# A change to a kernel

A Trainium2 kernel in raw Bass. Each change is traced through the code before it is run; then its result is given, and at the end why.

## The inputs

From the reference program:

~~~python
D_MODEL = 1024
BATCH = 1
SEQ = 1024
DEPTH = 1
CTX_LEN = 256
GRID_W = 64
D_MIX = D_MODEL
HEAD_DIM = 64
D_ATTN = D_MIX // 2
N_Q_HEADS = D_ATTN // HEAD_DIM
N_KV_HEADS = 2
Q_PER_KV = N_Q_HEADS // N_KV_HEADS
D_KV = N_KV_HEADS * HEAD_DIM
D_LRU = D_MIX - D_ATTN
LRU_BLOCKS = 8
LRU_BLOCK = D_LRU // LRU_BLOCKS
CONV_W = 4
CONV_PAD_LEFT = 2
RG_C = 8.0
ROPE_THETA = 10000.0
ROPE_FREQS = HEAD_DIM // 4
Q_BLOCK = 128
D_IN = D_ATTN + 2 * D_KV + 2 * D_LRU
PEER_HEADS = 8
PEER_NKEYS = 128
PEER_N = PEER_NKEYS * PEER_NKEYS
PEER_DKEY = 256
PEER_TOPK = 16
PEER_CHUNK = 128
N_MOD = 6
EPS = 1e-6
kernel_name = "hybrid_rglru_gqa_peer_prefix_dit"
_drawn_inputs = setup_inputs
def setup_inputs(seed: int = 0) -> dict:
    key = jax.random.key(seed)
    ks = jax.random.split(key, 26)
    f32 = jnp.float32
    def nrm(k, shape, scale):
        return jax.random.normal(k, shape, f32) * scale
    def gain(k, n):
        return 1.0 + 0.02 * jax.random.normal(k, (DEPTH, n), f32)
    a0 = jax.random.uniform(ks[25], (DEPTH, 2, D_LRU), f32, 0.9, 0.999)
    rg_lambda = jnp.log(a0) - jnp.log1p(-a0)
    return {
        "x": nrm(ks[0], (BATCH, SEQ, D_MODEL), 1.0),
        "c": nrm(ks[1], (BATCH, D_MODEL), 1.0),
        "ctx": nrm(ks[2], (BATCH, CTX_LEN, D_MODEL), 1.0),
        "c_ctx": nrm(ks[3], (D_MODEL,), 1.0),
        "w_mod": nrm(ks[4], (DEPTH, D_MODEL, N_MOD * D_MODEL), 0.5 * D_MODEL ** -0.5),
        "b_mod": nrm(ks[5], (DEPTH, N_MOD * D_MODEL), 0.01),
        "g_pre_mix": gain(ks[6], D_MODEL),
        "g_post_mix": gain(ks[7], D_MODEL),
        "g_pre_ffn": gain(ks[8], D_MODEL),
        "g_post_ffn": gain(ks[9], D_MODEL),
        "w_in": nrm(ks[10], (DEPTH, D_MODEL, D_IN), D_MODEL ** -0.5),
        "q_norm_g": gain(ks[11], HEAD_DIM),
        "k_norm_g": gain(ks[12], HEAD_DIM),
        "conv_w": nrm(ks[13], (DEPTH, CONV_W, D_LRU), CONV_W ** -0.5),
        "conv_b": nrm(ks[14], (DEPTH, D_LRU), 0.01),
        "rg_wa": nrm(ks[15], (DEPTH, 2, LRU_BLOCKS, LRU_BLOCK, LRU_BLOCK), LRU_BLOCK ** -0.5),
        "rg_ba": nrm(ks[16], (DEPTH, 2, D_LRU), 0.01),
        "rg_wi": nrm(ks[17], (DEPTH, 2, LRU_BLOCKS, LRU_BLOCK, LRU_BLOCK), LRU_BLOCK ** -0.5),
        "rg_bi": nrm(ks[18], (DEPTH, 2, D_LRU), 0.01),
        "rg_lambda": rg_lambda,
        "w_out": nrm(ks[19], (DEPTH, D_MIX, D_MODEL), D_MIX ** -0.5),
        "peer_wq": nrm(ks[20], (DEPTH, D_MODEL, PEER_HEADS * PEER_DKEY), D_MODEL ** -0.5),
        "peer_subkeys": nrm(ks[21], (DEPTH, PEER_HEADS, 2, PEER_NKEYS, PEER_DKEY // 2), (PEER_DKEY // 2) ** -0.5),
        "peer_u": nrm(ks[22], (DEPTH, PEER_N, D_MODEL), D_MODEL ** -0.5),
        "peer_v": nrm(ks[23], (DEPTH, PEER_N, D_MODEL), D_MODEL ** -0.5),
    }
def setup_inputs(seed=0):
    import zlib
    import numpy as np
    out = dict(_drawn_inputs(seed))
    spreads = {}
    factors = {'g_post_ffn': 8.0, 'q_norm_g': 8.0, 'k_norm_g': 8.0, 'rg_ba': 8.0, 'rg_bi': 6.926}
    for name, (base, spread) in spreads.items():
        noise = np.random.default_rng([zlib.crc32(name.encode()), seed]).standard_normal(out[name].shape)
        drawn = base * np.exp(spread * noise) if base else spread * noise
        out[name] = __import__('jax').numpy.asarray(drawn.astype(out[name].dtype))
    for name, factor in factors.items():
        out[name] = (out[name] * factor).astype(out[name].dtype)
    return out
~~~

## The kernel

This version passes the check below. Parts that the changes do not touch are left out, as marked.

~~~python
from contextlib import ExitStack
import numpy as np
import concourse.bass as bass
from concourse import mybir
ALU = mybir.AluOpType
ACT = mybir.ActivationFunctionType
AX = mybir.AxisListType.X
F32 = mybir.dt.float32
U32 = mybir.dt.uint32
P = 128
D = 1024
KT = D // P
SEQ, CTX = 1024, 256
GRID_W = 64
NX, NC_ = SEQ // P, CTX // P
NTOK = NX + NC_
HD = 64
NQ, NKV = 8, 2
D_ATTN = NQ * HD
D_KV = NKV * HD
D_LRU = 512
LF = D_LRU // P
D_IN = D_ATTN + 2 * D_KV + 2 * D_LRU
QKV = D_ATTN + 2 * D_KV
CONV_W, PADL = 4, 2
GAP = 3
XLW = PADL + CTX + GAP + SEQ + 1
LW = CTX + GAP + SEQ
RG_C = 8.0
KEYS = CTX + SEQ
PH, NK, DK = 8, 128, 128
TOPK = 16
SLOTS = PH * TOPK
RING = 8
DIAGS = 4
EPS = 1e-6
NEG = -3.0e38
GELU_C, GELU_K = 0.044715, 0.7978845608028654
ATT_T = 3 * NQ
FRONT = (("out", 0), ("out", 1), ("hxT", 0), ("q", 0), ("q", 1), ("qT", 0), ("s", 0))
LATER = (("q", 2, 2), ("q", 3, 10), ("qT", 1, 18), ("s", 1, 44))
PER_HEAD = 10
MIX_AT, XM_AT, HXT_AT, QT_AT, SIM_AT = 97, 101, 107, (120, SLOTS + 20), (124, SLOTS + 46)
TOP_AT = (SLOTS + 4, SLOTS + 49)
TOP_EVERY = 8
HEAD_START = 6
V_VEC = [j for j in range(SLOTS) if j % 2 == 1]
V_PE = [j for j in range(SLOTS) if j not in V_VEC]
RANK = {j: i for part in (V_VEC, V_PE) for i, j in enumerate(part)}
assert len(V_PE) % DIAGS == 0
PAIR_STEPS = 31
CHUNK_STEPS = 185
class Chain:
    def __init__(self, eng, sem):
        self.eng, self.sem, self.base, self.k = eng, sem, 0, 0
    def step(self, ins):
        self.k += 1
        return ins.then_inc(self.sem, 1)
    def sync(self):
        self.eng.wait_ge(self.sem, self.base + self.k)
    def link(self, ins):
        self.step(ins)
        self.sync()
    def link_alone(self, ins, passed):
        self.link(ins)
        self.eng.sem_inc(passed, 1)
    def enter(self, i, per):
        self.start = self.base + self.k
        self.per = per
        self.base, self.k = self.start + i * per, 0
    def leave(self, count):
        assert self.k == self.per, (self.k, self.per)
        self.base, self.k = self.start + count * self.per, 0
def layer(nc, t):
    with ExitStack() as ctx:
        def sb(name, shape, dt=F32):
            return ctx.enter_context(nc.sbuf_tensor(name, shape, dt))
        def sem(name):
            return ctx.enter_context(nc.semaphore(name))
# ... lines 80 to 98 left out
        ARENA = 25680
        arena = sb("arena", [P, ARENA])
        at = [0]
        def view(n, *dims):
            assert at[0] + n <= ARENA, at[0] + n
            a = arena[:, at[0]:at[0] + n]
            at[0] += n
            if dims:
                names = "abcd"[:len(dims)]
                a = a.rearrange("p (%s) -> p %s" % (" ".join(names), " ".join(names)),
                                **dict(zip(names, dims)))
            return a
# ... lines 111 to 119 left out
        XL = view(LF * XLW, LF, XLW)
        Z = view(LF * SEQ, LF, SEQ)
# ... lines 122 to 150 left out
        att = view(4 * P, 4, P)
        xm_new, xm_cur, hx_new, hx_cur = (view(D) for _ in range(4))
        mix = view(D)
        hxT = view(KT * P, KT, P)
        sc = view(8 * NK, 8, NK)
        diag = view(DIAGS * P, DIAGS, P)
        ff = hxT.rearrange("p t n -> p (t n)")
        act_, gx, wt, gate, top = (view(SLOTS) for _ in range(5))
        idxf = gx
        vacc = hx_cur
        cand = view(TOPK * TOPK)
        cnd2 = view(TOPK * TOPK)
# ... lines 163 to 170 left out
        posu = sb("posu", [P, PH, TOPK], U32)
        idx_new = sb("idx_new", [P, SLOTS], U32)
        idx_u = sb("idx_u", [P, SLOTS], U32)
        idx_v = sb("idx_v", [P, SLOTS], U32)
        psum = ctx.enter_context(nc.psum_tensor("psum", [P, 8 * 512], F32))
        def bank(b, n=1):
            return psum[:, 512 * b:512 * (b + n)]
        q_scr = nc.dram_tensor("q_scr", (NX, P, 4 * P), F32, kind="Internal").ap()
        l_scr = nc.dram_tensor("l_scr", (LF, P, SEQ), F32, kind="Internal").ap()
        S = {n: sem(n) for n in (
# ... lines 181 to 191 left out
            "xm_var", "xm_sd", "hx_ready", "hxT_ready", "hxT_even", "hxT_odd", "q_ready", "q_out",
            "qT_ready", "qT_even", "qT_odd", "s_ready", "s_even", "s_odd", "gate_in", "gate_exp", "top_passed", "idx_ready",
            "xm_moved", "idx_taken", "u_opened", "v_opened", "u_used", "v_used", "vv_used", "gelu_in", "gelu_tanh", "w_ready", "diag_ready",
            "ffn_ready", "ffn_sq", "ffn_var", "ffn_sd", "ffn_read", "out_ready", "out_stored")}
# ... lines 196 to 198 left out
        def _(sp):
# ... lines 200 to 203 left out
            def mod_block(n):
                if n >= 2:
                    sp.wait_ge(S["wm_used"], n - 1)
                sp.dma_start(wm[:, n % 2, :, :], wmv[:, :, 512 * n:512 * n + 512])\
                    .then_inc(S["wm_loaded%d" % (n % 2)], 16)
# ... lines 209 to 239 left out
            sp.wait_ge(S["lru_ready"], LF * NTOK // 2)
            sp.wait_ge(S["z_ready"], LF * NX // 2)
            sp.dma_start(wq, t["wq"].rearrange("(t p) n -> p t n", p=P)).then_inc(S["wq_loaded"], 16)
            for f in range(LF):
# ... lines 244 to 246 left out
            def load_front(n, first):
                if not first:
                    sp.wait_ge(S["scores_ready"], NQ * n)
                sp.dma_start(qc, q_scr[bass.ds(n, 1)].rearrange("o p (j c) -> (o p) j c", j=4))\
                    .then_inc(S["q_loaded"], 16)
                if not first:
                    sp.wait_ge(S["out_half"], 2 * n)
                sp.dma_start(wo, wov[:, :, 0:512]).then_inc(S["wo_loaded"], 16)
                sp.dma_start(lc, l_scr[:, :, bass.ds(n * P, P)].rearrange("f p c -> p f c"))\
                    .then_inc(S["l_loaded"], 16)
            def load_rest(n, first):
                if not first:
                    sp.wait_ge(S["xm_moved"], n)
                sp.dma_start(xm_new, t["xin"][bass.ds(n + NC_, 1)].rearrange("o p d -> (o p) d"))\
                    .then_inc(S["xc_loaded"], 16)
                sp.wait_ge(S["out_half"], 2 * n + 1)
                sp.dma_start(wo, wov[:, :, 512:D]).then_inc(S["wo_loaded"], 16)
            def store(c):
                sp.wait_ge(S["out_ready"], c + 1)
                sp.dma_start(t["out"][bass.ds(c, 1)].rearrange("o p d -> (o p) d"), ff)\
                    .then_inc(S["out_stored"], 16)
                sp.wait_ge(S["out_stored"], 16 * c + 16)
                sp.sem_inc(S["ff_free"], 1)
            sp.sem_inc(S["ff_free"], 1)
            sp.wait_ge(S["q_stored"], 16 * NX)
            sp.wait_ge(S["lru_stored"], 16 * LF)
            load_front(0, True)
            load_rest(0, True)
            load_front(1, False)
            with sp.Fori(1, NX - 1) as n:
                load_rest(n, False)
                load_front(n + 1, False)
                store(n - 1)
            load_rest(NX - 1, False)
            store(NX - 2)
            store(NX - 1)
            sp.wait_ge(S["out_stored"], 16 * NX)
            sp.wait_ge(S["q_stored"], 16 * NX)
            sp.wait_ge(S["lru_stored"], 16 * LF)
        @block.gpsimd
        def _(pool):
            ch = Chain(pool, S["pool_chain"])
            ch.link(nc.gpsimd.memset(ident[:, :], 0.0))
            ch.link(nc.gpsimd.affine_select(out=ident[:, :], in_=ident[:, :], compare_op=ALU.not_equal, fill=1.0,
                                            base=0, pattern=[[-1, P]], channel_multiplier=1))
            nc.gpsimd.memset(ones, 1.0).then_inc(S["consts_made"], 1)
            nc.gpsimd.iota(iota16[:, :], pattern=[[1, TOPK]], base=0, channel_multiplier=0,
                           allow_small_or_imprecise_dtypes=True).then_inc(S["consts_made"], 1)
            pool.wait_ge(S["modc_ready"], 1)
            pool.wait_ge(S["wm_used"], 12)
            nc.gpsimd.memset(XL, 0.0).then_inc(S["bd_zeroed"], 1)
            nc.gpsimd.memset(bd, 0.0).then_inc(S["bd_zeroed"], 1)
            pool.sem_inc(S["q_free"], 1)
            with pool.Fori(0, NX) as x:
                pool.wait_ge(S["q_staged"], x + 1)
                pool.sem_inc(S["q_opened"], 1)
                pool.dma_start(q_scr[bass.ds(x, 1)].rearrange("o p n -> (o p) n"), qst)\
                    .then_inc(S["q_stored"], 16)
                pool.wait_ge(S["q_stored"], 16 * x + 16)
                pool.sem_inc(S["q_free"], 1)
            pool.sem_inc(S["v_used"], len(V_PE))
            pool.sem_inc(S["vv_used"], len(V_VEC))
            def v_free(c, j):
                if j in V_VEC:
                    pool.wait_ge(S["vv_used"], c * len(V_VEC) + RANK[j] + 1)
                else:
                    pool.wait_ge(S["v_used"], c * len(V_PE) + RANK[j] + 1)
            pool.wait_ge(S["lru_stored"], 16 * LF)
            pool.wait_ge(S["q_stored"], 16 * NX)
            def gather(table, idx, j, r):
                pool.indirect_dma_start(ring[:, r, :], None, t[table],
                                        bass.IndirectOffsetOnAxis(idx[:, j:j + 1], 0)).then_inc(got[r], 16)
            with pool.Fori(0, NX) as c:
                pool.wait_ge(S["idx_ready"], c + 1)
                pool.sem_inc(S["u_opened"], 1)
                ch.enter(c, 2)
                ch.link(nc.gpsimd.tensor_copy(idx_u[:, :], idx_new[:, :]))
                pool.sem_inc(S["idx_taken"], 1)
                for j in range(SLOTS):
                    if j < RING:
                        v_free(c, SLOTS - RING + j)
                    else:
                        pool.wait_ge(S["u_used"], c * SLOTS + j - RING + 1)
                    pool.sem_inc(S["u_opened"], 1)
                    gather("u", idx_u, j, j % RING)
                v_free(c, V_PE[-1])
                pool.sem_inc(S["v_opened"], 1)
                v_free(c, V_VEC[-1])
                pool.sem_inc(S["v_opened"], 1)
                ch.link(nc.gpsimd.tensor_copy(idx_v[:, :], idx_u[:, :]))
                for j in range(SLOTS):
                    if j < RING:
                        pool.wait_ge(S["u_used"], c * SLOTS + SLOTS - RING + j + 1)
                    else:
                        v_free(c + 1, j - RING)
                    pool.sem_inc(S["v_opened"], 1)
                    gather("v", idx_v, j, j % RING)
            ch.leave(NX)
        def wait(eng, name, val):
            if isinstance(val, int) and val <= 0:
                return
            eng.wait_ge(S[name], val)
        @block.scalar
        def _(act):
            ch = Chain(act, S["act_chain"])
            A = nc.scalar.activation
# ... lines 353 to 415 left out
            def probs(n, h):
                a, b = 44 + h % 2, 46 + h % 2
                act.wait_ge(S["negmax_ready"], n * NQ + h + 1)
                wait(act, "pt_ready", n * ATT_T + 3 * h)
                A(pr, psum[:, 0:KEYS], ACT.Exp, scale=HD ** -0.5, bias=small[:, a:a + 1],
                  accum_out=small[:, b:b + 1]).then_inc(S["probs_ready"], 1)
            def att_step(n, h):
                for g in range(3):
                    k = 4 if g < 2 else 2
                    act.wait_ge(S["pt_ready"], n * ATT_T + 3 * h + g + 1)
                    A(pT[:, 4 * g:4 * g + k, :], bank(3 + (3 * h + g) % 2)[:, 0:k * P], ACT.Copy)\
                        .then_inc(S["pt_out"], 1)
                if h + 1 < NQ:
                    probs(n, h + 1)
                act.wait_ge(S["pv_ready"], n * NQ + h + 1)
                o = 64 * (h % 2)
                A(att[o:o + 64, h // 2, :], bank(5)[0:64, 128 * (h % 2):128 * (h % 2) + 128], ACT.Copy)\
                    .then_inc(S["att_ready"], 1)
            def post(n, step, i):
                if (step, i) == ("out", 1):
                    act.wait_ge(S["out_half"], 2 * n + 2)
                    wait(act, "idx_ready", n)
                    A(mix, psum[:, 0:D], ACT.Square, accum_out=small[:, 48:49]).then_inc(S["mix_sq"], 1)
                    act.wait_ge(S["mix_var"], n + 1)
                    A(small[:, 49:50], small[:, 49:50], ACT.Sqrt).then_inc(S["mix_sd"], 1)
                    act.wait_ge(S["xm_ready"], n + 1)
                    A(mix, xm_new, ACT.Square, accum_out=small[:, 48:49]).then_inc(S["xm_sq"], 1)
                    act.wait_ge(S["xm_var"], n + 1)
                    A(small[:, 49:50], small[:, 49:50], ACT.Sqrt).then_inc(S["xm_sd"], 1)
                elif step == "hxT":
                    act.wait_ge(S["hxT_ready"], n + 1)
                    wait(act, "ff_free", n)
                    A(hxT[:, 4:8, :], bank(4), ACT.Copy).then_inc(S["hxT_odd"], 1)
                elif step == "q":
                    act.wait_ge(S["q_ready"], 4 * n + i + 1)
                    A(q_tok[:, 512 * (i % 2):512 * (i % 2) + 512], bank(i % 2), ACT.Copy).then_inc(S["q_out"], 1)
                elif step == "qT":
                    act.wait_ge(S["qT_ready"], 2 * n + i + 1)
                    A(q_T[:, 4:8, :], bank(4), ACT.Copy).then_inc(S["qT_odd"], 1)
                elif step == "s":
                    act.wait_ge(S["s_ready"], 2 * n + i + 1)
                    wait(act, "sc_used", 2 * n + i)
                    A(sc[:, 4:8, :], bank(5), ACT.Copy).then_inc(S["s_odd"], 1)
            def diags(c, lo, hi):
                if lo == 0:
                    act.wait_ge(S["w_ready"], c + 1)
                for j in range(lo, min(hi, SLOTS)):
                    if j in V_PE:
                        k = RANK[j]
                        act.wait_ge(S["v_used"], (c + 1) * len(V_PE) + k + 1 - DIAGS)
                        A(diag[:, k % DIAGS, :], ident[:, :], ACT.Copy, scale=wt[:, j:j + 1])\
                            .then_inc(S["diag_ready"], 1)
            def gates(n):
                act.wait_ge(S["gate_in"], n + 1)
                A(gate, gate, ACT.Exp).then_inc(S["gate_exp"], 1)
            def finish(c):
                act.wait_ge(S["ffn_ready"], c + 1)
                act.wait_ge(S["ff_free"], c + 1)
                A(ff, vacc, ACT.Square, accum_out=small[:, 52:53]).then_inc(S["ffn_sq"], 1)
                act.wait_ge(S["ffn_var"], c + 1)
                A(small[:, 53:54], small[:, 53:54], ACT.Sqrt).then_inc(S["ffn_sd"], 1)
            def gelu(c):
                act.wait_ge(S["gelu_in"], c + 1)
                A(gx, gx, ACT.Tanh, scale=GELU_K).then_inc(S["gelu_tanh"], 1)
            probs(0, 0)
            for h in range(NQ):
                att_step(0, h)
            for step in FRONT + LATER:
                post(0, *step[:2])
            gates(0)
            with act.Fori(0, NX - 1) as c:
                probs(c + 1, 0)
                for h in range(NQ):
                    att_step(c + 1, h)
                for step in FRONT:
                    post(c + 1, *step)
                gelu(c)
                done = 0
                for step, i, slot in LATER:
                    ahead = V_PE[RANK[next(j for j in V_PE if j >= slot)] + DIAGS]
                    diags(c, done, ahead)
                    done = ahead
                    post(c + 1, step, i)
                diags(c, done, SLOTS)
                gates(c + 1)
                finish(c)
            gelu(NX - 1)
            diags(NX - 1, 0, SLOTS)
            finish(NX - 1)
        @block.vector
        def _(dve):
            ch = Chain(dve, S["vec_chain"])
            V = nc.vector
            dve.sem_inc(S["ffn_read"], 1)
            dve.wait_ge(S["tanh_c"], 1)
            dve.wait_ge(S["consts_made"], 2)
            ch.link(V.scalar_tensor_tensor(csil, csil, 1.0, ccol, ALU.add, ALU.mult))
            ch.link(V.tensor_scalar(csil, csil, 0.5, None, ALU.mult))
            ch.step(V.tensor_copy(sil2, csil.rearrange("p i t -> p t i")))
            ch.link(V.tensor_copy(silb, csil[:, 0, :].unsqueeze(2).broadcast_to([P, KT, P])))
            dve.sem_inc(S["silu_ready"], 1)
            def mod_row(n):
                dve.wait_ge(S["wm_used"], n + 1)
                src, at_ = bank(n % 2), slice(512 * (n % 2), 512 * (n % 2) + 512)
                if n < 4:
                    ins = V.tensor_copy(rowm[0:2, 512 * n:512 * n + 512], src[0:2, :])
                elif n < 6:
                    ins = V.tensor_tensor(G1[:, at_], src, G1[:, at_], ALU.mult)
                elif n < 8:
                    ins = V.tensor_copy(B2[:, at_], src)
                elif n < 10:
                    ins = V.scalar_tensor_tensor(A2[:, at_], src, 1.0, A2[:, at_], ALU.add, ALU.mult)
# ... lines 528 to 555 left out
            def pair(m, latent):
# ... lines 557 to 561 left out
                ch.link(V.reciprocal(small[:, 4:6], small[:, 2:4]))
                ch.step(V.tensor_scalar(xp[:, 0, :], xp[:, 0, :], small[:, 4:5], None, ALU.mult))
                V.tensor_scalar(xp[:, 1, :], xp[:, 1, :], small[:, 5:6], None, ALU.mult)\
                    .then_inc(S["xn_ready"], 1)
                sc_, sh_ = (0, 1) if latent else (2, 3)
# ... lines 567 to 596 left out
                            def half_of(ap, which, heads=k_):
                                ap = ap.rearrange("p (h x s f) -> p h x s f", x=2, s=2, f=16)
                                return ap[:, :, :, which, :]
# ... lines 600 to 630 left out
            lb = lrub[:, :, :, :].rearrange("p d g f -> p (d g f)")
            ch.step(V.tensor_scalar(lb, lb, 0.5, None, ALU.mult))
            dve.wait_ge(S["lam_exp"], 1)
            ch.link(V.tensor_scalar(lt[:, 2, :], lt[:, 1, :], 2.0, None, ALU.add))
            ch.link(V.reciprocal(lt[:, 2, :], lt[:, 2, :]))
            ch.link(V.tensor_tensor(lt[:, 1, :], lt[:, 1, :], lt[:, 2, :], ALU.mult))
            ch.link(V.tensor_tensor(lt[:, 2, :], lt[:, 1, :], lt[:, 1, :], ALU.mult))
            ch.link(V.tensor_scalar(lt[:, 3, :], lt[:, 2, :], 1.0 / 17, None, ALU.mult))
            for k in range(15, 1, -2):
                ch.link(V.scalar_tensor_tensor(lt[:, 3, :], lt[:, 3, :], 1.0 / k, lt[:, 2, :], ALU.add, ALU.mult))
            ch.link(V.scalar_tensor_tensor(lt[:, 3, :], lt[:, 3, :], 1.0, lt[:, 1, :], ALU.add, ALU.mult))
            ch.link(V.tensor_scalar(lt[:, 4, :], lamf, -1.0, 0.0, ALU.mult, ALU.max))
            ch.link(V.scalar_tensor_tensor(lt[:, 4, :], lt[:, 3, :], 2.0, lt[:, 4, :], ALU.mult, ALU.add))
            ch.link(V.tensor_scalar(lruk[:, :], lt[:, 4, :], -RG_C / 2, None, ALU.mult))
            dve.sem_inc(S["lruk_ready"], 1)
            lx = slice(CTX + GAP, LW)
# ... lines 647 to 688 left out
                dve.sem_inc(S["lru_out"], 1)
                dve.sem_inc(S["lru_used"], 1)
            def negmax(n, h):
                a = 44 + h % 2
                dve.wait_ge(S["scores_ready"], n * NQ + h + 1)
                ch.link(V.tensor_reduce(small[:, a:a + 1], psum[:, 0:KEYS], AX, ALU.max))
                V.tensor_scalar(small[:, a:a + 1], small[:, a:a + 1], -HD ** -0.5, None, ALU.mult)\
                    .then_inc(S["negmax_ready"], 1)
            def att_step(n, h):
                b = 46 + h % 2
                dve.wait_ge(S["probs_ready"], n * NQ + h + 1)
                ch.link(V.reciprocal(small[:, b:b + 1], small[:, b:b + 1]))
                V.tensor_scalar(pr, pr, small[:, b:b + 1], None, ALU.mult).then_inc(S["probs_normed"], 1)
                if h + 1 < NQ:
                    negmax(n, h + 1)
            def root(count, at_, sq, var, sd):
                dve.wait_ge(S[sq], count)
                V.tensor_scalar(small[:, at_ + 1:at_ + 2], small[:, at_:at_ + 1], 1.0 / D, EPS,
                                ALU.mult, ALU.add).then_inc(S[var], 1)
                dve.wait_ge(S[sd], count)
                ch.link(V.reciprocal(small[:, at_ + 2:at_ + 3], small[:, at_ + 1:at_ + 2]))
            def top16(vals, idx, src, scratch):
                passed = S["top_passed"]
                ch.link_alone(V.max(vals[:, 0:8], src), passed)
                ch.step(V.max_index(idx[:, 0:8], vals[:, 0:8], src))
                ch.link_alone(V.match_replace(scratch, vals[:, 0:8], src, NEG), passed)
                ch.link_alone(V.max(vals[:, 8:16], scratch), passed)
                ch.link_alone(V.max_index(idx[:, 8:16], vals[:, 8:16], scratch), passed)
            def retrieve(n, u, fill, open_half):
                for j in range(4):
                    fill(TOP_AT[u] + TOP_EVERY * j)
                    dve.sem_inc(S["top_passed"], 1)
                    h = 4 * u + j
                    for p_ in range(2):
                        top16(tv[:, p_, :], ixu[:, h, p_, :], sc[:, 2 * j + p_, :], tk)
                    ch.link(V.tensor_tensor(cand.rearrange("p (a b) -> p a b", a=TOPK),
                                            tv[:, 0, :].unsqueeze(2).broadcast_to([P, TOPK, TOPK]),
                                            tv[:, 1, :].unsqueeze(1).broadcast_to([P, TOPK, TOPK]), ALU.add))
                    dve.sem_inc(S["top_passed"], 1)
                    top16(top[:, TOPK * h:TOPK * h + TOPK], posu[:, h, :], cand, cnd2)
                dve.sem_inc(S["sc_used"], 1)
                if u == 0:
                    open_half(1)
                fill(TOP_AT[u] + TOP_EVERY * 4)
                hs = slice(4 * u, 4 * u + 4)
                ch.step(V.tensor_scalar(pabu[:, 0], posu[:, hs, :], 4, None, ALU.logical_shift_right))
                ch.link(V.tensor_scalar(pabu[:, 1], posu[:, hs, :], 15, None, ALU.bitwise_and))
                for p_ in range(2):
                    ch.link(V.tensor_tensor(
                        oneh.rearrange("p h k a -> p (h k) a"),
                        pabu[:, p_].rearrange("p h k -> p (h k)").unsqueeze(2).broadcast_to([P, 4 * TOPK, TOPK]),
                        iota16[:, :].unsqueeze(1).broadcast_to([P, 4 * TOPK, TOPK]), ALU.is_equal))
                    ch.link(V.tensor_tensor(oneh, oneh, ixu[:, hs, p_, :].unsqueeze(2)
                                            .broadcast_to([P, 4, TOPK, TOPK]), ALU.mult))
                    ch.link(V.tensor_reduce(selv[:, p_], oneh, AX, ALU.add))
                if u == 0:
                    wait(dve, "idx_taken", n)
                ch.link(V.scalar_tensor_tensor(idxf[:, 64 * u:64 * u + 64],
                                               selv[:, 0].rearrange("p h k -> p (h k)"), float(NK),
                                               selv[:, 1].rearrange("p h k -> p (h k)"), ALU.mult, ALU.add))
                ch.link(V.tensor_copy(idx_new[:, 64 * u:64 * u + 64], idxf[:, 64 * u:64 * u + 64]))
            def post(n, fill):
                fill(MIX_AT)
                root(n + 1, 48, "mix_sq", "mix_var", "mix_sd")
                ch.link(V.scalar_tensor_tensor(mix, psum[:, 0:D], small[:, 50:51], G1, ALU.mult, ALU.mult))
                dve.wait_ge(S["xc_loaded"], 16 * n + 16)
                ch.link(V.tensor_tensor(xm_new, xm_new, mix, ALU.add))
                dve.sem_inc(S["xm_ready"], 1)
                fill(XM_AT)
                root(n + 1, 48, "xm_sq", "xm_var", "xm_sd")
                ch.link(V.scalar_tensor_tensor(hx_new, xm_new, small[:, 50:51], A2, ALU.mult, ALU.mult))
                ch.link(V.tensor_tensor(hx_new, hx_new, B2, ALU.add))
                dve.sem_inc(S["hx_ready"], 1)
                fill(HXT_AT)
                dve.wait_ge(S["hxT_ready"], n + 1)
                wait(dve, "ff_free", n)
                V.tensor_copy(hxT[:, 0:4, :], bank(3)).then_inc(S["hxT_even"], 1)
                def open_half(u):
                    fill(QT_AT[u])
                    dve.wait_ge(S["qT_ready"], 2 * n + u + 1)
                    V.tensor_copy(q_T[:, 0:4, :], bank(3)).then_inc(S["qT_even"], 1)
                open_half(0)
                for u in range(2):
                    fill(SIM_AT[u])
                    dve.wait_ge(S["s_ready"], 2 * n + u + 1)
                    ch.link(V.tensor_copy(sc[:, 0:4, :], bank(2)))
                    dve.sem_inc(S["s_even"], 1)
                    dve.wait_ge(S["s_odd"], 2 * n + u + 1)
                    dve.sem_inc(S["top_passed"], 1)
                    retrieve(n, u, fill, open_half)
                t3 = top.rearrange("p (h k) -> p h k", k=TOPK)
                g3 = gate.rearrange("p (h k) -> p h k", k=TOPK)
                V.tensor_tensor(g3, t3, t3[:, :, 0:1].broadcast_to([P, PH, TOPK]), ALU.subtract)\
                    .then_inc(S["gate_in"], 1)
                dve.sem_inc(S["idx_ready"], 1)
            def gates(n):
                g3 = gate.rearrange("p (h k) -> p h k", k=TOPK)
                dve.wait_ge(S["gate_exp"], n + 1)
                ch.link(V.tensor_reduce(small[:, 56:64], g3, AX, ALU.add))
                ch.link(V.reciprocal(small[:, 56:64], small[:, 56:64]))
                ch.link(V.tensor_tensor(g3, g3, small[:, 56:64].unsqueeze(2).broadcast_to([P, PH, TOPK]), ALU.mult))
            def move():
                ch.step(V.tensor_copy(xm_cur, xm_new))
                ch.link(V.tensor_copy(hx_cur, hx_new))
                dve.sem_inc(S["xm_moved"], 1)
            def u_slots(c, lo, hi, tokens):
                for j in range(lo, hi):
                    r = j % RING
                    dve.wait_ge(got[r], c * (16 * 2 * SLOTS // RING) + 16 * (j // RING + 1))
                    V.tensor_tensor_reduce(ring[:, r, :], ring[:, r, :], tokens, 1.0, 0.0, ALU.mult, ALU.add,
                                           act_[:, j:j + 1]).then_inc(S["u_used"], 1)
            def weights(c):
                dve.wait_ge(S["u_used"], c * SLOTS + SLOTS)
                ch.link(V.tensor_tensor(gx, act_, act_, ALU.mult))
                ch.link(V.tensor_scalar(gx, gx, GELU_C, 1.0, ALU.mult, ALU.add))
                V.tensor_tensor(gx, gx, act_, ALU.mult).then_inc(S["gelu_in"], 1)
                dve.wait_ge(S["v_used"], c * len(V_PE) + len(V_PE))
                ch.link(V.scalar_tensor_tensor(wt, act_, 0.5, gate, ALU.mult, ALU.mult))
                dve.wait_ge(S["gelu_tanh"], c + 1)
                ch.link(V.scalar_tensor_tensor(wt, gx, 1.0, wt, ALU.add, ALU.mult))
                dve.sem_inc(S["w_ready"], 1)
            def v_slots(c, lo, hi):
                for j in range(lo, hi):
                    if j not in V_VEC:
                        continue
                    r, k = j % RING, RANK[j]
                    if k:
                        dve.wait_ge(S["vv_used"], c * len(V_VEC) + len(V_VEC) + k)
                    dve.wait_ge(got[r], c * (16 * 2 * SLOTS // RING) + 16 * (SLOTS // RING + j // RING + 1))
                    if k == 0:
                        ins = V.tensor_scalar(vacc, ring[:, r, :], wt[:, j:j + 1], None, ALU.mult)
                    else:
                        ins = V.scalar_tensor_tensor(vacc, ring[:, r, :], wt[:, j:j + 1], vacc, ALU.mult, ALU.add)
                    ins.then_inc(S["vv_used"], 1)
            def finish(c):
                dve.wait_ge(S["vv_used"], (c + 2) * len(V_VEC))
                dve.wait_ge(S["v_used"], (c + 2) * len(V_PE))
                ch.link(V.tensor_tensor(vacc, bank(6, 2), vacc, ALU.add))
                dve.sem_inc(S["ffn_read"], 1)
                dve.sem_inc(S["ffn_ready"], 1)
                root(c + 1, 52, "ffn_sq", "ffn_var", "ffn_sd")
                ch.link(V.scalar_tensor_tensor(ff, vacc, small[:, 54:55], G2, ALU.mult, ALU.mult))
                ch.link(V.tensor_tensor(ff, ff, xm_cur, ALU.add))
                dve.sem_inc(S["out_ready"], 1)
            negmax(0, 0)
            for h in range(NQ):
                att_step(0, h)
            post(0, lambda upto: None)
            u_slots(0, 0, HEAD_START, hx_new)
            gates(0)
            move()
            with dve.Fori(0, NX - 1) as c:
                ch.enter(c, CHUNK_STEPS)
                done = [HEAD_START]
                def fill(upto):
                    lo, hi = done[0], min(upto, 2 * SLOTS)
                    if hi <= lo:
                        return
                    u_slots(c, lo, min(hi, SLOTS), hx_cur)
                    if lo < SLOTS <= hi:
                        weights(c)
                    v_slots(c, max(lo - SLOTS, 0), hi - SLOTS)
                    done[0] = hi
                negmax(c + 1, 0)
                for h in range(NQ):
                    fill(PER_HEAD * (h + 1))
                    att_step(c + 1, h)
                post(c + 1, fill)
                fill(2 * SLOTS)
                u_slots(c + 1, 0, HEAD_START, hx_new)
                gates(c + 1)
                finish(c)
                move()
            ch.leave(NX - 1)
            u_slots(NX - 1, HEAD_START, SLOTS, hx_cur)
            weights(NX - 1)
            v_slots(NX - 1, 0, SLOTS)
            finish(NX - 1)
        @block.tensor
        def _(pe):
            M = nc.tensor.matmul
            T = nc.tensor.transpose
            pe.wait_ge(S["consts_made"], 2)
            def mod_block(n):
                w = 2 if n < 4 else P
                wait(pe, "mod_out", n - 1)
                pe.wait_ge(S["wm_loaded%d" % (n % 2)], 16 * (n // 2 + 1))
                out = bank(n % 2)[0:w, :]
                M(out, lhsT=ones[0:1, 0:w], rhs=bmod[0:1, 512 * n:512 * n + 512], start=True, stop=False)
                for kt in range(KT):
                    lhs = sil2[:, kt, :] if n < 4 else silb[:, kt, :]
                    ins = M(out, lhsT=lhs, rhs=wm[:, n % 2, kt, :], start=False, stop=(kt == KT - 1))
                ins.then_inc(S["wm_used"], 1)
            pe.wait_ge(S["silu_ready"], 1)
            pe.wait_ge(S["bmod_loaded"], 16)
            for n in range(4):
                mod_block(n)
            pe.wait_ge(S["mod_out"], 4)
            for j in range(2 * KT):
                ins = T(bank(2)[:, 2 * j:2 * j + 2], rowm[0:2, j * P:(j + 1) * P], ident[0:2, 0:2])
            ins.then_inc(S["modT_ready"], 1)
            for n in range(4, 12):
                mod_block(n)
            pe.wait_ge(S["mod_out"], 12)
            pe.wait_ge(S["w_in_loaded"], 16)
            def pair(m, latent):
# ... lines 895 to 951 left out
            def scores(n, h):
                if h == 0:
                    pe.wait_ge(S["q_loaded"], 16 * n + 16)
                    wait(pe, "s_even", 2 * n)
                    wait(pe, "s_odd", 2 * n)
                wait(pe, "probs_ready", n * NQ + h)
                o = 64 * (h % 2)
                for b in range(0, KEYS, 512):
                    w = min(512, KEYS - b)
                    ins = M(psum[:, b:b + w], lhsT=qc[o:o + 64, h // 2, :], rhs=kT[o:o + 64, h // 4, b:b + w],
                            start=True, stop=True)
                ins.then_inc(S["scores_ready"], 1)
            def att_step(n, h):
                if h + 1 < NQ:
                    scores(n, h + 1)
                pe.wait_ge(S["probs_normed"], n * NQ + h + 1)
                for g in range(3):
                    l = 3 * h + g
                    wait(pe, "pt_out", n * ATT_T + l - 1)
                    for j in range(4 if g < 2 else 2):
                        kt = 4 * g + j
                        ins = T(bank(3 + l % 2)[:, j * P:(j + 1) * P], pr[:, kt * P:(kt + 1) * P], ident[:, :])
                    ins.then_inc(S["pt_ready"], 1)
                wait(pe, "att_ready", n * NQ + h - 1)
                for g in range(3):
                    l = 3 * h + g
                    pe.wait_ge(S["pt_out"], n * ATT_T + l + 1)
                    for kt in range(4 * g, 4 * g + (4 if g < 2 else 2)):
                        ins = M(bank(5)[0:64, 128 * (h % 2):128 * (h % 2) + 128],
                                lhsT=v[:, kt, 64 * (h // 4):64 * (h // 4) + 64], rhs=pT[:, kt, :],
                                start=(kt == 0), stop=(kt == NTOK - 1))
                ins.then_inc(S["pv_ready"], 1)
            def post(n, step, i):
                if step == "out":
                    if i == 0:
                        pe.wait_ge(S["att_ready"], n * NQ + NQ)
                        pe.wait_ge(S["l_loaded"], 16 * n + 16)
                    pe.wait_ge(S["wo_loaded"], 32 * n + 16 + 16 * i)
                    for kt in range(KT):
                        ins = M(bank(i), lhsT=att[:, kt, :] if kt < 4 else lc[:, kt - 4, :], rhs=wo[:, kt, :],
                                start=(kt == 0), stop=(kt == KT - 1))
                    ins.then_inc(S["out_half"], 1)
                elif step == "hxT":
                    pe.wait_ge(S["hx_ready"], n + 1)
                    for kt in range(KT):
                        ins = T(psum[:, 1536 + kt * P:1536 + (kt + 1) * P], hx_new[:, kt * P:(kt + 1) * P], ident[:, :])
                    ins.then_inc(S["hxT_ready"], 1)
                elif step == "q":
                    pe.wait_ge(S["hxT_even"], n + 1)
                    pe.wait_ge(S["hxT_odd"], n + 1)
                    pe.wait_ge(S["wq_loaded"], 16)
                    pe.wait_ge(S["sub_loaded"], 16)
                    for kt in range(KT):
                        ins = M(bank(i % 2), lhsT=hxT[:, kt, :], rhs=wq[:, kt, 512 * i:512 * i + 512],
                                start=(kt == 0), stop=(kt == KT - 1))
                    ins.then_inc(S["q_ready"], 1)
                elif step == "qT":
                    pe.wait_ge(S["q_out"], 4 * n + 2 * i + 2)
                    for j in range(8):
                        ins = T(psum[:, 1536 + j * P:1536 + (j + 1) * P], q_tok[:, j * P:(j + 1) * P], ident[:, :])
                    ins.then_inc(S["qT_ready"], 1)
                elif step == "s":
                    pe.wait_ge(S["qT_even"], 2 * n + i + 1)
                    pe.wait_ge(S["qT_odd"], 2 * n + i + 1)
                    if i:
                        pe.wait_ge(S["s_even"], 2 * n + i)
                        pe.wait_ge(S["s_odd"], 2 * n + i)
                    for j in range(8):
                        ins = M(bank(2 if j < 4 else 5)[:, (j % 4) * P:(j % 4 + 1) * P], lhsT=q_T[:, j, :],
                                rhs=skT[:, 8 * i + j, :], start=True, stop=True)
                    ins.then_inc(S["s_ready"], 1)
            def v_slots(c, lo, hi):
                if lo == 0:
                    pe.wait_ge(S["ffn_read"], c + 1)
                for j in range(lo, hi):
                    if j not in V_PE:
                        continue
                    r, k = j % RING, RANK[j]
                    pe.wait_ge(S["diag_ready"], c * len(V_PE) + k + 1)
                    pe.wait_ge(got[r], c * (16 * 2 * SLOTS // RING) + 16 * (SLOTS // RING + j // RING + 1))
                    for b in range(2):
                        ins = M(bank(6 + b), lhsT=diag[:, k % DIAGS, :], rhs=ring[:, r, 512 * b:512 * b + 512],
                                start=(k == 0), stop=(k == len(V_PE) - 1))
                    ins.then_inc(S["v_used"], 1)
            scores(0, 0)
            for h in range(NQ):
                att_step(0, h)
            for step in FRONT + LATER:
                post(0, *step[:2])
            with pe.Fori(0, NX - 1) as c:
                scores(c + 1, 0)
                for h in range(NQ):
                    att_step(c + 1, h)
                for step in FRONT:
                    post(c + 1, *step)
                done = 0
                for step, i, slot in LATER:
                    v_slots(c, done, slot)
                    done = slot
                    post(c + 1, step, i)
                v_slots(c, done, SLOTS)
            v_slots(NX - 1, 0, SLOTS)
def _rope_tables():
    f = np.float32
    nf = HD // 4
    inv = f(10000.0) ** (-np.arange(nf, dtype=f) / f(nf))
    pos = np.arange(SEQ)
    ang = np.stack([(pos // GRID_W).astype(f)[:, None] * inv, (pos % GRID_W).astype(f)[:, None] * inv], 1)
    cos, sin = np.cos(ang), np.sin(ang)
    cos = np.stack([cos, cos], 2).reshape(SEQ, HD)
    sin = np.stack([-sin, sin], 2).reshape(SEQ, HD)
    cos = np.concatenate([np.ones((CTX, HD), f), cos])
    sin = np.concatenate([np.zeros((CTX, HD), f), sin])
    return [np.ascontiguousarray(a.reshape(NTOK, P, HD).transpose(1, 0, 2).astype(f)) for a in (cos, sin)]
def kernel(**inputs):
    import concourse.bacc as bacc
    from concourse.bass_utils import run_bass_kernel_spmd as run
    one = {n: np.ascontiguousarray(np.asarray(a)) for n, a in inputs.items()}
    cos, sin = _rope_tables()
    def cols(a):
        return np.moveaxis(a.reshape(a.shape[:-1] + (-1, P)), -1, 0)
    arrays = {
        "xin": np.concatenate([one["ctx"][0], one["x"][0]]).reshape(NTOK, P, D),
        "c": one["c"].reshape(D), "c_ctx": one["c_ctx"], "w_mod": one["w_mod"][0], "b_mod": one["b_mod"],
        "g_pre_mix": cols(one["g_pre_mix"][0]), "g_post_mix": one["g_post_mix"], "g_pre_ffn": one["g_pre_ffn"],
        "g_post_ffn": one["g_post_ffn"], "w_in": one["w_in"][0], "q_norm_g": one["q_norm_g"],
        "k_norm_g": one["k_norm_g"],
        "conv_w": cols(one["conv_w"][0]).transpose(0, 2, 1), "conv_b": cols(one["conv_b"][0]),
        "lru_bias": np.stack([cols(one["rg_ba"][0]), cols(one["rg_bi"][0])], 2),
# ... lines 1081 to 1086 left out
    t = {n: nc.dram_tensor("in_" + n, a.shape, F32, kind="ExternalInput").ap() for n, a in arrays.items()}
    t["out"] = nc.dram_tensor("out", (NX, P, D), F32, kind="ExternalOutput").ap()
# ... lines 1089 to 1093 left out
~~~

## The check

Each version is built for the chip and then run in the instruction-level simulator with its race detector on. The run must end, and the outputs must be finite and agree with the reference within bounds. A version can fail by a data race, a semaphore race, a deadlock, NaN or inf, wrong values, a read of memory that it has not written, or a refusal by the build. The simulator fills memory that was never written with NaN and refuses most reads of bytes that still belong to an earlier tile.

## Change 1, to the kernel above

~~~diff
--- before.py
+++ after.py
@@ -37,13 +37,14 @@
 NEG = -3.0e38
 GELU_C, GELU_K = 0.044715, 0.7978845608028654
 ATT_T = 3 * NQ
-FRONT = (("out", 0), ("out", 1), ("hxT", 0), ("q", 0), ("q", 1), ("qT", 0), ("s", 0))
-LATER = (("q", 2, 2), ("q", 3, 10), ("qT", 1, 18), ("s", 1, 44))
-PER_HEAD = 10
-MIX_AT, XM_AT, HXT_AT, QT_AT, SIM_AT = 97, 101, 107, (120, SLOTS + 20), (124, SLOTS + 46)
+AFTER = (("out", 0), ("out", 1), ("hxT", 0), ("q", 0), ("q", 1), ("qT", 0), ("s", 0), ("q", 2), ("q", 3), ("qT", 1),
+         ("s", 1))
+PER_HEAD = 8
+MIX_AT, XM_AT, HXT_AT, QT_AT, SIM_AT = 93, 97, 103, (118, SLOTS + 2), (121, SLOTS + 46)
 TOP_AT = (SLOTS + 4, SLOTS + 49)
 TOP_EVERY = 8
-HEAD_START = 6
+LAST_SIM = 44
+HEAD_START = (5, 7)
 V_VEC = [j for j in range(SLOTS) if j % 2 == 1]
 V_PE = [j for j in range(SLOTS) if j not in V_VEC]
 RANK = {j: i for part in (V_VEC, V_PE) for i, j in enumerate(part)}
@@ -480,23 +481,20 @@
             probs(0, 0)
             for h in range(NQ):
                 att_step(0, h)
-            for step in FRONT + LATER:
-                post(0, *step[:2])
+            for step in AFTER:
+                post(0, *step)
             gates(0)
             with act.Fori(0, NX - 1) as c:
                 probs(c + 1, 0)
                 for h in range(NQ):
                     att_step(c + 1, h)
-                for step in FRONT:
+                for step in AFTER[:-1]:
                     post(c + 1, *step)
                 gelu(c)
-                done = 0
-                for step, i, slot in LATER:
-                    ahead = V_PE[RANK[next(j for j in V_PE if j >= slot)] + DIAGS]
-                    diags(c, done, ahead)
-                    done = ahead
-                    post(c + 1, step, i)
-                diags(c, done, SLOTS)
+                ahead = V_PE[RANK[next(j for j in V_PE if j >= LAST_SIM)] + DIAGS]
+                diags(c, 0, ahead)
+                post(c + 1, *AFTER[-1])
+                diags(c, ahead, SLOTS)
                 gates(c + 1)
                 finish(c)
             gelu(NX - 1)
@@ -714,26 +712,29 @@
                 ch.link_alone(V.match_replace(scratch, vals[:, 0:8], src, NEG), passed)
                 ch.link_alone(V.max(vals[:, 8:16], scratch), passed)
                 ch.link_alone(V.max_index(idx[:, 8:16], vals[:, 8:16], scratch), passed)
-            def retrieve(n, u, fill, open_half):
+            def retrieve(n, u, fill):
                 for j in range(4):
                     fill(TOP_AT[u] + TOP_EVERY * j)
                     dve.sem_inc(S["top_passed"], 1)
                     h = 4 * u + j
                     for p_ in range(2):
+                        if p_:
+                            fill(TOP_AT[u] + TOP_EVERY * j + 3)
+                            dve.sem_inc(S["top_passed"], 1)
                         top16(tv[:, p_, :], ixu[:, h, p_, :], sc[:, 2 * j + p_, :], tk)
+                    fill(TOP_AT[u] + TOP_EVERY * j + 5)
                     ch.link(V.tensor_tensor(cand.rearrange("p (a b) -> p a b", a=TOPK),
                                             tv[:, 0, :].unsqueeze(2).broadcast_to([P, TOPK, TOPK]),
                                             tv[:, 1, :].unsqueeze(1).broadcast_to([P, TOPK, TOPK]), ALU.add))
                     dve.sem_inc(S["top_passed"], 1)
                     top16(top[:, TOPK * h:TOPK * h + TOPK], posu[:, h, :], cand, cnd2)
                 dve.sem_inc(S["sc_used"], 1)
-                if u == 0:
-                    open_half(1)
                 fill(TOP_AT[u] + TOP_EVERY * 4)
                 hs = slice(4 * u, 4 * u + 4)
                 ch.step(V.tensor_scalar(pabu[:, 0], posu[:, hs, :], 4, None, ALU.logical_shift_right))
                 ch.link(V.tensor_scalar(pabu[:, 1], posu[:, hs, :], 15, None, ALU.bitwise_and))
                 for p_ in range(2):
+                    fill(TOP_AT[u] + TOP_EVERY * 4 + 3 * p_)
                     ch.link(V.tensor_tensor(
                         oneh.rearrange("p h k a -> p (h k) a"),
                         pabu[:, p_].rearrange("p h k -> p (h k)").unsqueeze(2).broadcast_to([P, 4 * TOPK, TOPK]),
@@ -741,6 +742,7 @@
                     ch.link(V.tensor_tensor(oneh, oneh, ixu[:, hs, p_, :].unsqueeze(2)
                                             .broadcast_to([P, 4, TOPK, TOPK]), ALU.mult))
                     ch.link(V.tensor_reduce(selv[:, p_], oneh, AX, ALU.add))
+                fill(TOP_AT[u] + TOP_EVERY * 4 + 6)
                 if u == 0:
                     wait(dve, "idx_taken", n)
                 ch.link(V.scalar_tensor_tensor(idxf[:, 64 * u:64 * u + 64],
@@ -773,9 +775,11 @@
                     dve.wait_ge(S["s_ready"], 2 * n + u + 1)
                     ch.link(V.tensor_copy(sc[:, 0:4, :], bank(2)))
                     dve.sem_inc(S["s_even"], 1)
+                    if u == 0:
+                        open_half(1)
                     dve.wait_ge(S["s_odd"], 2 * n + u + 1)
                     dve.sem_inc(S["top_passed"], 1)
-                    retrieve(n, u, fill, open_half)
+                    retrieve(n, u, fill)
                 t3 = top.rearrange("p (h k) -> p h k", k=TOPK)
                 g3 = gate.rearrange("p (h k) -> p h k", k=TOPK)
                 V.tensor_tensor(g3, t3, t3[:, :, 0:1].broadcast_to([P, PH, TOPK]), ALU.subtract)\
@@ -820,12 +824,13 @@
                     else:
                         ins = V.scalar_tensor_tensor(vacc, ring[:, r, :], wt[:, j:j + 1], vacc, ALU.mult, ALU.add)
                     ins.then_inc(S["vv_used"], 1)
-            def finish(c):
+            def finish(c, between):
                 dve.wait_ge(S["vv_used"], (c + 2) * len(V_VEC))
                 dve.wait_ge(S["v_used"], (c + 2) * len(V_PE))
                 ch.link(V.tensor_tensor(vacc, bank(6, 2), vacc, ALU.add))
                 dve.sem_inc(S["ffn_read"], 1)
                 dve.sem_inc(S["ffn_ready"], 1)
+                between()
                 root(c + 1, 52, "ffn_sq", "ffn_var", "ffn_sd")
                 ch.link(V.scalar_tensor_tensor(ff, vacc, small[:, 54:55], G2, ALU.mult, ALU.mult))
                 ch.link(V.tensor_tensor(ff, ff, xm_cur, ALU.add))
@@ -834,12 +839,12 @@
             for h in range(NQ):
                 att_step(0, h)
             post(0, lambda upto: None)
-            u_slots(0, 0, HEAD_START, hx_new)
+            u_slots(0, 0, HEAD_START[1], hx_new)
             gates(0)
             move()
             with dve.Fori(0, NX - 1) as c:
                 ch.enter(c, CHUNK_STEPS)
-                done = [HEAD_START]
+                done = [HEAD_START[1]]
                 def fill(upto):
                     lo, hi = done[0], min(upto, 2 * SLOTS)
                     if hi <= lo:
@@ -855,15 +860,15 @@
                     att_step(c + 1, h)
                 post(c + 1, fill)
                 fill(2 * SLOTS)
-                u_slots(c + 1, 0, HEAD_START, hx_new)
+                u_slots(c + 1, 0, HEAD_START[0], hx_new)
                 gates(c + 1)
-                finish(c)
+                finish(c, lambda: u_slots(c + 1, *HEAD_START, hx_new))
                 move()
             ch.leave(NX - 1)
-            u_slots(NX - 1, HEAD_START, SLOTS, hx_cur)
+            u_slots(NX - 1, HEAD_START[1], SLOTS, hx_cur)
             weights(NX - 1)
             v_slots(NX - 1, 0, SLOTS)
-            finish(NX - 1)
+            finish(NX - 1, lambda: None)
         @block.tensor
         def _(pe):
             M = nc.tensor.matmul
@@ -1036,20 +1041,15 @@
             scores(0, 0)
             for h in range(NQ):
                 att_step(0, h)
-            for step in FRONT + LATER:
-                post(0, *step[:2])
+            for step in AFTER:
+                post(0, *step)
             with pe.Fori(0, NX - 1) as c:
                 scores(c + 1, 0)
                 for h in range(NQ):
                     att_step(c + 1, h)
-                for step in FRONT:
+                for step in AFTER:
                     post(c + 1, *step)
-                done = 0
-                for step, i, slot in LATER:
-                    v_slots(c, done, slot)
-                    done = slot
-                    post(c + 1, step, i)
-                v_slots(c, done, SLOTS)
+                v_slots(c, 0, SLOTS)
             v_slots(NX - 1, 0, SLOTS)
 def _rope_tables():
     f = np.float32
~~~

### Trace

1. The diff, in order.
- Constants: FRONT/LATER become AFTER. Fill targets move, LAST_SIM=44, and HEAD_START=(5,7).
- ACT: `("q",2)`, `("q",3)`, `("qT",1)` now precede `gelu(c)`. Only `("s",1)` sits between two `diags` calls.
- DVE `retrieve`: more fills, one more `top_passed` increment per head, and `open_half` removed.
- DVE `post`: `open_half(1)` moves to just after `s_even`; it touches q_T[:,0:4] and bank 3.
- DVE `finish`: takes `between`, which runs u slots 5 and 6 of the next chunk on ring, act_, hx_new.
- PE: all of AFTER runs before any `v_slots`; banks 0 to 5, then 6 and 7.

2. Constants. Both prologues iterate two-element tuples with `post(0, *step)`, which matches `post(n, step, i)`. No printed use of FRONT, LATER or integer HEAD_START remains. The definitions of q_tok, q_T, pr, tk, tv and oneh are partly left out, so their aliasing cannot be read directly.

3. Does early `q 2` on PE overwrite bank 0 before ACT has read q 0? `qT 0` waits `q_out >= 4n+2` and precedes it on PE. Bank 1 is covered by the same wait. ACT overwrites q_tok only after `q_ready >= 4n+3`. The Trainium skill's TensorE page says MATMULs start and complete in program order, so the `qT 0` transposes reading q_tok are finished. Closed.

4. `qT 1` writes banks 3 and 4. Their readers are the DVE and ACT copies of half 0. `s 0` waits `qT_even >= 2n+1` and `qT_odd >= 2n+1` before `q 2` begins. The copies into q_T for half 1 wait `qT_ready >= 2n+2`, which follows the `s 0` matmuls reading q_T. Neither PSUM nor q_T is overwritten early.

5. `s 1` writes banks 2 and 5 after `s_even >= 2n+1` and `s_odd >= 2n+1`. ACT overwrites sc[:,4:8] only after `sc_used >= 2n+1`, issued when DVE has synced the last top16 of half 0. DVE rewrites sc[:,0:4] after retrieve(0) in its own order. The next `scores(n+1,0)` waits for both counts at 2n+2, protecting banks 2 and 5. Good.

6. Can the new orders form a cycle? Take c=0, n=1.
- DVE reaches fill(121), copies bank 2, increments s_even to 3, then `open_half(1)` calls fill(130). This runs u slots 121..127, weights(0), and v slots 0 and 1.
- `weights` needs `gelu_tanh >= 1`. ACT must first finish s 0, q 2, q 3 and qT 1. ACT's s 0 needs `s_ready >= 3` and `sc_used >= 2`, both set. PE supplies q 2, q 3 and qT 1 from hxT and q_out alone, with no half-1 DVE copy required. ACT reaches gelu.
- Vec slot 1 needs got[1]. Pool gathers v slots 0..7 after u_used only, plus the previous chunk's counts, which are pre-incremented for c=0. It arrives.
- DVE then waits `qT_ready >= 4` and increments qT_even to 4. PE has every input of s 1 and moves on to v_slots.

7. Does PE putting s 1 ahead of all v slots starve DVE? Before qT_even=4, DVE needs only vec slot 1, which needs no PE slot. From TOP_AT[0]=132 onward PE is in or about to enter v_slots. Its `s_odd >= 3` came from ACT's s 0, which precedes gelu. No cycle.

8. ACT's LAST_SIM position: slot 44 has rank 22, so ahead is V_PE[26]=52. `diags` therefore reaches k=25, slot 50, which waits `v_used >= (c+1)*64+22`, meaning PE slots through 42. Gather 42 follows gather 41, which needs vec slot 33. Before `sc_used`, DVE has filled to 132+24+5=161, vec slots through 31 only. Is DVE blocked on ACT here? After `sc_used` it does fill(164), then 167 and 170, then fill(174), with no s_odd wait. fill(170) covers slots 33 to 41, and fill(174) asks for 43 and 45. Gather 45 needs frees through 37, which diags already issued supply. ACT finishes its 26 diags and finds sc_used satisfied. DVE then gets s_odd.

9. Middle and late fills: half 1 goes from 177 to 177+32+6=215, then 256. ACT has resumed with diags from 52 to the end by then, and PE needs nothing else from ACT. The last vec slot is 127, whose gather needs slot 119. Closed.

10. Chain count: CHUNK_STEPS=185 is unchanged. No `ch.step` or `ch.link` is added or removed. `weights` still fires once, in fill(130) since 121<128<=130. u_slots and v_slots use other semaphores. The assertion total stays the same.

11. gx and idxf alias. weights(c) finishes with gx, including ACT's Tanh, through `gelu_tanh` inside open_half(1). The first idxf write comes later, after fill(170). idx_new for n=1 waits `idx_taken >= 1`. gate is read in weights and rewritten only at the end of post. wt is complete before w_ready and not rewritten until v_used shows all previous PE slots done.

12. Added fills inside top16 sequences: vals, idx, tk and cand are disjoint in printed use from ring, vacc and act_. Each max result is linked before it is consumed. The unlinked `max_index` has no result consumed before later syncs. v_slots waits on its own vv_used predecessor, satisfying the skill's warning that DRAIN does not make same-engine read-after-write safe. top_passed grows to 122 per chunk, with no printed waiter.

13. `between` runs `u_slots(c+1, 5, 7, hx_new)`. At c=0 it waits got[5] and got[6] >= 512·16/256·8+16: per chunk 16·2·128/8=512, so 528. Pool's chunk-1 gathers for slots 5 and 6 need old vec slot 125 and PE slot 126, completed before `finish` proceeds. Their idx_ready came in post. hx_new holds chunk c+1; act_ columns 5 and 6 were last read by weights(c). `move` follows, and the next fill starts at 7, so each slot is visited once. The final tail starts at HEAD_START[1]=7 for chunk 7.

14. Does `between` disturb the normalization? ACT Square reads vacc and writes ff; slots 5 and 6 touch neither. `move` overwrites vacc only after `ffn_sq` and `ffn_sd` have been waited. hxT, aliased by ff, has no PE readers outstanding. No race appears.

15. Hidden aliases: oneh used to be written after open_half(1) and still is. q_tok writes and ACT q_T writes already overlapped the first top16 group. DVE's q_T[:,0:4] copy is newly earlier than those top16s, and its PE read may now run beside them. A tk or tv alias there is possible only in unseen lines; nothing printed suggests it.

16. Weighing: the riskiest new access is DVE's early overwrite of q_T[:,0:4], closed against PE by `dve.wait_ge(S["qT_ready"], 2 * n + u + 1)`. The tightest progress condition is step 8, closed by `sc_used` preceding the next fills. No printed fault remains, so the forecast is a pass.

Verdict before the run: it passes the check (chance of passing: 87 in 100).

### Result

The version passed the check.

## Why change 1 passed

A near version deadlocked:

~~~text
DeadlockException: Deadlock detected!
simulate(): machine quiescent with 7 timeline(s) still parked — deadlock:
  Core 0: DVE waits for PL, PL waits for PE, PE waits for DVE.
  The program has branches, so an instruction said to be still to come may never run.
  Core 0: DVE is stuck at I-6961 (TensorScalarPtr, kernel.py:825): got1 (Sem217) is 272 and must be >= 288. PL I-295 (DMACopy, kernel.py:318) adds 16 on each pass of its loop, and PL is stuck in that loop at I-1527; 31 more instructions would add to it.
[cut]
~~~

From that version to this one:

~~~diff
--- before.py
+++ after.py
@@ -41,5 +41,5 @@
          ("s", 1))
 PER_HEAD = 8
-MIX_AT, XM_AT, HXT_AT, QT_AT, SIM_AT = 93, 97, 103, (118, SLOTS + 28), (121, SLOTS + 46)
+MIX_AT, XM_AT, HXT_AT, QT_AT, SIM_AT = 93, 97, 103, (118, SLOTS + 2), (121, SLOTS + 46)
 TOP_AT = (SLOTS + 4, SLOTS + 49)
 TOP_EVERY = 8
@@ -713,5 +713,5 @@
                 ch.link_alone(V.max(vals[:, 8:16], scratch), passed)
                 ch.link_alone(V.max_index(idx[:, 8:16], vals[:, 8:16], scratch), passed)
-            def retrieve(n, u, fill, open_half):
+            def retrieve(n, u, fill):
                 for j in range(4):
                     fill(TOP_AT[u] + TOP_EVERY * j)
@@ -730,6 +730,4 @@
                     top16(top[:, TOPK * h:TOPK * h + TOPK], posu[:, h, :], cand, cnd2)
                 dve.sem_inc(S["sc_used"], 1)
-                if u == 0:
-                    open_half(1)
                 fill(TOP_AT[u] + TOP_EVERY * 4)
                 hs = slice(4 * u, 4 * u + 4)
@@ -778,7 +776,9 @@
                     ch.link(V.tensor_copy(sc[:, 0:4, :], bank(2)))
                     dve.sem_inc(S["s_even"], 1)
+                    if u == 0:
+                        open_half(1)
                     dve.wait_ge(S["s_odd"], 2 * n + u + 1)
                     dve.sem_inc(S["top_passed"], 1)
-                    retrieve(n, u, fill, open_half)
+                    retrieve(n, u, fill)
                 t3 = top.rearrange("p (h k) -> p h k", k=TOPK)
                 g3 = gate.rearrange("p (h k) -> p h k", k=TOPK)
~~~

PE now runs all of `AFTER` before `v_slots(c, 0, SLOTS)`. It therefore consumes no v slot until `s 1` passes `pe.wait_ge(S["qT_even"], 2 * n + i + 1)`. DVE must supply that increment while needing no v row beyond the eight ring slots.

Here `open_half(1)` follows `s_even` directly and first calls fill(130). That asks for v slots 0 and 1 only, so just vector slot 1. Gathers 0 to 7 wait on `u_used`, not on PE's current v work. ACT reaches `gelu` without any half-1 copy by DVE, so `weights` can finish. PE then passes `s 1` and frees slot 0.

The near version raised `qT_even` only after four heads of `retrieve`. There fill(140) reaches slot 9, whose wait is 16·(16+1+1)=288 on got1. The message shows 272, the value after gather 1 with c=0. Gather 9 stands behind gather 8, which waits for PE slot 0, while PE waits for `qT_even`. That is the printed ring DVE, PL, PE.

Moving the call alone would not do: fill(156) would also reach slot 9 (not run). The rule is in-order waiting plus ring reuse, read from the code and confirmed by the message.

On a chip. No chip run of this version is shown, and a pass in the simulator leaves that open.

The trace in hindsight. Steps 6 and 7 decided it: only vector slot 1 is needed before `qT_even` reaches 4. Step 13 is false in "512·16/256·8+16": that evaluates to 272, while the code gives 1·512+16=528, as its next words say. Step 8 is false in "frees through 37, which diags already issued supply": slot 37 is a vector slot, freed through `vv_used` by DVE in fill(167). The order still holds. Step 16 names step 8 as the tightest progress condition, but the run that broke was the one of steps 6 and 7. Steps 2 and 15 left possible aliases in unprinted lines; the pass reports no fault from them in the simulator.

To carry over. When an engine's ring-consuming work is moved behind a wait, compute the highest ring slot its partner demands before raising that semaphore, and check that neither its gather nor any gather queued before it needs a slot the blocked engine must free.
